# Deepening the cache-tile ring and moving some branch gates into the query/key store, with the SBUF layout and waits that go with it

A Trainium2 kernel in raw Bass, reviewed for correctness before it was run.

## The reference

~~~python
import jax, jax.numpy as jnp
from jax import lax
import numpy as np
D_MODEL = 1024
BATCH = 1
SEQ = 256
DEPTH = 2
DEC_BATCH = 8
DEC_SEQ = 8
PAST_LEN = 2048
PAGE_SIZE = 128
HEAD_DIM = 64
ROT_DIM = HEAD_DIM // 4
ROPE_THETA = 500000.0
DIL_PAIRS = ((128, 1), (512, 4), (2048, 16))
N_GROUPS_A = 3
HEADS_PER_GROUP_A = 4
A_OUT = HEADS_PER_GROUP_A * HEAD_DIM
N_HEADS_B = 8
N_KV_B = 2
GQA_B = N_HEADS_B // N_KV_B
WINDOW_B = 128
B_Q = N_HEADS_B * HEAD_DIM
B_KV = N_KV_B * HEAD_DIM
IN_COLS = N_GROUPS_A * 3 * A_OUT + B_Q + 2 * B_KV + 2 * D_MODEL
D_FF = ((8 * D_MODEL // 3 + 127) // 128) * 128
BLK = 128
NORM_EPS = 1e-6
NEG = -1e30
SCALE = HEAD_DIM ** -0.5
kernel_name = "hybrid_dilated_sinkgqa_macaron_decode_step"
def _rms(x, g):
    xf = x.astype(jnp.float32)
    y = xf * lax.rsqrt(jnp.mean(xf * xf, axis=-1, keepdims=True) + NORM_EPS)
    return (y * g.astype(jnp.float32)).astype(x.dtype)
def _swiglu(h, wg, wu, wd):
    return (jax.nn.silu(h @ wg) * (h @ wu)) @ wd
def _rope(x, pos):
    half = ROT_DIM // 2
    inv = ROPE_THETA ** (-(jnp.arange(half, dtype=jnp.float32) * 2.0 / ROT_DIM))
    ang = pos.astype(jnp.float32)[:, None] * inv[None, :]
    cos = jnp.cos(ang)[:, None, :]
    sin = jnp.sin(ang)[:, None, :]
    xr = x[..., :ROT_DIM].astype(jnp.float32)
    x1, x2 = xr[..., :half], xr[..., half:]
    rot = jnp.concatenate([x1 * cos - x2 * sin, x2 * cos + x1 * sin], axis=-1).astype(x.dtype)
    return jnp.concatenate([rot, x[..., ROT_DIM:]], axis=-1)
def _softmax_stats(s, valid):
    s = jnp.where(valid, s, NEG)
    m = jnp.max(s, axis=-1, keepdims=True)
    e = jnp.exp(s - m)
    den = jnp.sum(e, axis=-1, keepdims=True)
    return e / den, (m + jnp.log(den))[..., 0]
def _band_attn(q, k, v, n_back):
    N, L, Hk, G, Dh = q.shape
    nb = -(-L // BLK)
    Lp = nb * BLK
    pad = Lp - L
    qb = jnp.pad(q, ((0, 0), (0, pad), (0, 0), (0, 0), (0, 0))).reshape(N, nb, BLK, Hk, G, Dh)
    kp = jnp.pad(k, ((0, 0), (BLK, pad), (0, 0), (0, 0))).reshape(N, nb + 1, BLK, Hk, Dh)
    vp = jnp.pad(v, ((0, 0), (BLK, pad), (0, 0), (0, 0))).reshape(N, nb + 1, BLK, Hk, Dh)
    kw = jnp.concatenate([kp[:, :-1], kp[:, 1:]], axis=2)
    vw = jnp.concatenate([vp[:, :-1], vp[:, 1:]], axis=2)
    s = jnp.einsum('nbqhgd,nbkhd->nbhgqk', qb, kw, preferred_element_type=jnp.float32)
    b = jnp.arange(nb)[:, None, None]
    r = jnp.arange(BLK)[None, :, None]
    c = jnp.arange(2 * BLK)[None, None, :]
    dist = BLK + r - c
    valid = (dist >= 0) & (dist <= n_back) & ((b - 1) * BLK + c >= 0)
    p, lse = _softmax_stats(s, valid[None, :, None, None])
    o = jnp.einsum('nbhgqk,nbkhd->nbqhgd', p.astype(v.dtype), vw,
                   preferred_element_type=jnp.float32).astype(v.dtype)
    o = o.reshape(N, Lp, Hk, G, Dh)[:, :L]
    lse = lse.transpose(0, 1, 4, 2, 3).reshape(N, Lp, Hk, G)[:, :L]
    return o, lse
def _dilated_prompt(q, k, v, window, dil):
    N, L, H, Dh = q.shape
    Ls = L // dil
    def strided(x):
        return x.reshape(N, Ls, dil, H, Dh).transpose(0, 2, 1, 3, 4).reshape(N * dil, Ls, H, Dh)
    o, lse = _band_attn(strided(q)[:, :, :, None], strided(k), strided(v), window // dil)
    o = o[:, :, :, 0].reshape(N, dil, Ls, H, Dh).transpose(0, 2, 1, 3, 4).reshape(N, L, H, Dh)
    lse = lse[..., 0].reshape(N, dil, Ls, H).transpose(0, 2, 1, 3).reshape(N, L, H)
    return o, lse
def _dilated_sample(q, k_new, v_new, buf, window, dil):
    N, T, H, Dh = q.shape
    Lb = buf.shape[1]
    kc = jnp.concatenate([buf[:, :, 0], k_new], axis=1)
    vc = jnp.concatenate([buf[:, :, 1], v_new], axis=1)
    idx = Lb + jnp.arange(T)[:, None] - dil * jnp.arange(window // dil + 1)[None, :]
    valid = idx >= 0
    idxc = jnp.maximum(idx, 0)
    kg = kc[:, idxc]
    vg = vc[:, idxc]
    s = jnp.einsum('nthd,ntjhd->nhtj', q, kg, preferred_element_type=jnp.float32)
    p, lse = _softmax_stats(s, valid[None, None])
    o = jnp.einsum('nhtj,ntjhd->nthd', p.astype(vg.dtype), vg,
                   preferred_element_type=jnp.float32).astype(vg.dtype)
    keep = min(window, Lb + T)
    new_buf = jnp.concatenate([buf, jnp.stack([k_new, v_new], axis=2)], axis=1)[:, Lb + T - keep:]
    return o, lse.transpose(0, 2, 1), new_buf
def _window_sample(q, k_new, v_new, buf):
    T = q.shape[1]
    Lb = buf.shape[1]
    kc = jnp.concatenate([buf[:, :, 0], k_new], axis=1)
    vc = jnp.concatenate([buf[:, :, 1], v_new], axis=1)
    s = jnp.einsum('nthgd,nkhd->nhgtk', q, kc, preferred_element_type=jnp.float32)
    dist = Lb + jnp.arange(T)[:, None] - jnp.arange(Lb + T)[None, :]
    valid = (dist >= 0) & (dist < WINDOW_B)
    p, lse = _softmax_stats(s, valid[None, None, None])
    o = jnp.einsum('nhgtk,nkhd->nthgd', p.astype(vc.dtype), vc,
                   preferred_element_type=jnp.float32).astype(vc.dtype)
    keep = min(WINDOW_B, Lb + T)
    new_buf = jnp.concatenate([buf, jnp.stack([k_new, v_new], axis=2)], axis=1)[:, Lb + T - keep:]
    return o, lse.transpose(0, 3, 1, 2), new_buf
def _mixer_inputs(h, w_in, pos):
    N, L, _ = h.shape
    sizes = [A_OUT] * (3 * N_GROUPS_A) + [B_Q, B_KV, B_KV, D_MODEL, D_MODEL]
    cuts = [int(c) for c in np.cumsum(sizes)[:-1]]
    parts = jnp.split(h @ w_in, cuts, axis=-1)
    groups = []
    for g in range(N_GROUPS_A):
        q, k, v = (p.reshape(N, L, HEADS_PER_GROUP_A, HEAD_DIM) for p in parts[3 * g:3 * g + 3])
        groups.append((_rope(q, pos) * SCALE, _rope(k, pos), v))
    bq, bk, bv, ga, gb = parts[3 * N_GROUPS_A:]
    bq = (_rope(bq.reshape(N, L, N_HEADS_B, HEAD_DIM), pos) * SCALE).reshape(N, L, N_KV_B, GQA_B, HEAD_DIM)
    bk = _rope(bk.reshape(N, L, N_KV_B, HEAD_DIM), pos)
    bv = bv.reshape(N, L, N_KV_B, HEAD_DIM)
    return groups, bq, bk, bv, ga, gb
def _mixer_output(oa_list, la_list, ob, lb, ga, gb, sinks, w_ba, w_bb, w_out):
    N, L = ga.shape[:2]
    wts = jax.nn.softmax(jnp.stack(la_list, axis=0), axis=0)
    oa = jnp.sum(wts[..., None] * jnp.stack(oa_list, axis=0).astype(jnp.float32), axis=0)
    oa = oa.astype(ga.dtype).reshape(N, L, A_OUT)
    sink_scale = jax.nn.sigmoid(lb - sinks.reshape(N_KV_B, GQA_B).astype(jnp.float32))
    ob = (ob.astype(jnp.float32) * sink_scale[..., None]).astype(ga.dtype).reshape(N, L, B_Q)
    merged = jax.nn.sigmoid(ga) * (oa @ w_ba) + jax.nn.sigmoid(gb) * (ob @ w_bb)
    return merged @ w_out
def _mixer_prompt(h, w_in, sinks, w_ba, w_bb, w_out):
    L = h.shape[1]
    pos = jnp.arange(L)
    groups, bq, bk, bv, ga, gb = _mixer_inputs(h, w_in, pos)
    oa, la, bufs = [], [], []
    for (q, k, v), (window, dil) in zip(groups, DIL_PAIRS):
        o, lse = _dilated_prompt(q, k, v, window, dil)
        oa.append(o)
        la.append(lse)
        keep = min(window, L)
        bufs.append(jnp.stack([k[:, L - keep:], v[:, L - keep:]], axis=2))
    ob, lb = _band_attn(bq, bk, bv, WINDOW_B - 1)
    keep = min(WINDOW_B, L)
    bufs.append(jnp.stack([bk[:, L - keep:], bv[:, L - keep:]], axis=2))
    return _mixer_output(oa, la, ob, lb, ga, gb, sinks, w_ba, w_bb, w_out), bufs
def _mixer_sample(h, bufs_a, buf_b, w_in, sinks, w_ba, w_bb, w_out):
    T = h.shape[1]
    pos = PAST_LEN + jnp.arange(T)
    groups, bq, bk, bv, ga, gb = _mixer_inputs(h, w_in, pos)
    oa, la, new_bufs = [], [], []
    for (q, k, v), buf, (window, dil) in zip(groups, bufs_a, DIL_PAIRS):
        o, lse, nb = _dilated_sample(q, k, v, buf, window, dil)
        oa.append(o)
        la.append(lse)
        new_bufs.append(nb)
    ob, lb, nbb = _window_sample(bq, bk, bv, buf_b)
    new_bufs.append(nbb)
    return _mixer_output(oa, la, ob, lb, ga, gb, sinks, w_ba, w_bb, w_out), new_bufs
def setup_inputs(seed: int = 0) -> dict:
    key = jax.random.key(seed)
    ks = iter(jax.random.split(key, 24))
    f32 = jnp.float32
    def nrm(shape, scale):
        return jax.random.normal(next(ks), shape, f32) * scale
    def gain(shape):
        return 1.0 + 0.05 * jax.random.normal(next(ks), shape, f32)
    inp = {}
    inp["x_prompt"] = nrm((BATCH, SEQ, D_MODEL), 1.0)
    inp["x_sample"] = nrm((DEC_BATCH, DEC_SEQ, D_MODEL), 1.0)
    inp["cache_a1"] = nrm((DEPTH, DEC_BATCH, min(DIL_PAIRS[0][0], PAST_LEN), 2, HEADS_PER_GROUP_A, HEAD_DIM), 1.0)
    inp["cache_a2"] = nrm((DEPTH, DEC_BATCH, min(DIL_PAIRS[1][0], PAST_LEN), 2, HEADS_PER_GROUP_A, HEAD_DIM), 1.0)
    inp["cache_a3"] = nrm((DEPTH, DEC_BATCH, min(DIL_PAIRS[2][0], PAST_LEN), 2, HEADS_PER_GROUP_A, HEAD_DIM), 1.0)
    inp["cache_b"] = nrm((DEPTH, DEC_BATCH, min(WINDOW_B, PAST_LEN), 2, N_KV_B, HEAD_DIM), 1.0)
    inp["norm_ffn1"] = gain((DEPTH, D_MODEL))
    inp["ffn1_gate"] = nrm((DEPTH, D_MODEL, D_FF), D_MODEL ** -0.5)
    inp["ffn1_up"] = nrm((DEPTH, D_MODEL, D_FF), D_MODEL ** -0.5)
    inp["ffn1_down"] = nrm((DEPTH, D_FF, D_MODEL), D_FF ** -0.5)
    inp["norm_mix"] = gain((DEPTH, D_MODEL))
    inp["w_in"] = nrm((DEPTH, D_MODEL, IN_COLS), D_MODEL ** -0.5)
    inp["sinks"] = nrm((DEPTH, N_HEADS_B), 0.5)
    inp["w_branch_a"] = nrm((DEPTH, A_OUT, D_MODEL), A_OUT ** -0.5)
    inp["w_branch_b"] = nrm((DEPTH, B_Q, D_MODEL), B_Q ** -0.5)
    inp["w_out"] = nrm((DEPTH, D_MODEL, D_MODEL), D_MODEL ** -0.5)
    inp["norm_ffn2"] = gain((DEPTH, D_MODEL))
    inp["ffn2_gate"] = nrm((DEPTH, D_MODEL, D_FF), D_MODEL ** -0.5)
    inp["ffn2_up"] = nrm((DEPTH, D_MODEL, D_FF), D_MODEL ** -0.5)
    inp["ffn2_down"] = nrm((DEPTH, D_FF, D_MODEL), D_FF ** -0.5)
    inp["norm_final"] = gain((D_MODEL,))
    return inp
def reference(x_prompt, x_sample, cache_a1, cache_a2, cache_a3, cache_b,
              norm_ffn1, ffn1_gate, ffn1_up, ffn1_down,
              norm_mix, w_in, sinks, w_branch_a, w_branch_b, w_out,
              norm_ffn2, ffn2_gate, ffn2_up, ffn2_down, norm_final):
    xp, xs = x_prompt, x_sample
    pa1, pa2, pa3, pb = [], [], [], []
    sa1, sa2, sa3, sb = [], [], [], []
    for l in range(DEPTH):
        f1 = (ffn1_gate[l], ffn1_up[l], ffn1_down[l])
        f2 = (ffn2_gate[l], ffn2_up[l], ffn2_down[l])
        mw = (w_in[l], sinks[l], w_branch_a[l], w_branch_b[l], w_out[l])
        xp = xp + 0.5 * _swiglu(_rms(xp, norm_ffn1[l]), *f1)
        xs = xs + 0.5 * _swiglu(_rms(xs, norm_ffn1[l]), *f1)
        yp, bp = _mixer_prompt(_rms(xp, norm_mix[l]), *mw)
        ys, bs = _mixer_sample(_rms(xs, norm_mix[l]), (cache_a1[l], cache_a2[l], cache_a3[l]), cache_b[l], *mw)
        xp = xp + yp
        xs = xs + ys
        xp = xp + 0.5 * _swiglu(_rms(xp, norm_ffn2[l]), *f2)
        xs = xs + 0.5 * _swiglu(_rms(xs, norm_ffn2[l]), *f2)
        pa1.append(bp[0]); pa2.append(bp[1]); pa3.append(bp[2]); pb.append(bp[3])
        sa1.append(bs[0]); sa2.append(bs[1]); sa3.append(bs[2]); sb.append(bs[3])
    y_prompt = _rms(xp, norm_final)
    y_sample = _rms(xs, norm_final)
    return (y_prompt, y_sample,
            jnp.stack(pa1), jnp.stack(pa2), jnp.stack(pa3), jnp.stack(pb),
            jnp.stack(sa1), jnp.stack(sa2), jnp.stack(sa3), jnp.stack(sb))
_drawn_inputs = setup_inputs
def setup_inputs(seed=0):
    import zlib
    import numpy as np
    out = dict(_drawn_inputs(seed))
    spreads = {}
    factors = {'sinks': 8.0}
    for name, (base, spread) in spreads.items():
        noise = np.random.default_rng([zlib.crc32(name.encode()), seed]).standard_normal(out[name].shape)
        drawn = base * np.exp(spread * noise) if base else spread * noise
        out[name] = __import__('jax').numpy.asarray(drawn.astype(out[name].dtype))
    for name, factor in factors.items():
        out[name] = (out[name] * factor).astype(out[name].dtype)
    return out
~~~

## The kernel before

This version passed the check below.

Parts that the change does not touch are left out, as marked.

~~~python
from contextlib import ExitStack
import numpy as np
import concourse.bass as bass
from concourse import mybir
F32 = mybir.dt.float32
F32R = mybir.dt.float32r
ALU = mybir.AluOpType
ACT = mybir.ActivationFunctionType
P = 128
DEPTH = 2
D = 1024
SEQ = 256
NB, NT = 8, 8
TOK = SEQ + NB * NT
HD = 64
KD = D // P
F = ((8 * D // 3 + 127) // 128) * 128
KF = F // P
DILS = ((128, 1), (512, 4), (2048, 16))
NG = len(DILS)
SCALE = HD ** -0.5
EPS = 1e-6
NEG = -1e30
HALF = 32
CT = 13
WIN = 128
UT = 8
RAW = 4
RING = 4
DN_TILES = (6, 5, 6, 5)
DN_K0 = (0, 6, 11, 17)
BR_TILES = 6
W_OUT_AHEAD = 6
N_IN = 40
U_GU = (0, 132)
U_DN = (44, 176)
U_IN, U_BR, U_WO = 76, 116, 124
NU = 208
START_UNITS = (0, 3, 6, 7)
LOADS = (("x", 0), ("w", 0), ("x", 1), ("x", 2), ("w", 1), ("x", 3), ("w", 2), ("w", 3))
XPARTS = 4
R_GU, R_DN = (0, 68), (44, 112)
R_BR, R_WO = 52, 60
NR = 120
COLS = [("k", 3, 0), ("v", 3, 0)] + [("q", 3, c) for c in range(4)]
COLS += [("q", _g, _c) for _g in range(NG) for _c in range(2)]
COLS += [(_k, _g, _c) for _g in range(NG) for _k in "kv" for _c in range(2)]
COLS += [(_k, 0, _m) for _m in range(KD) for _k in ("ga", "gb")]
assert len(COLS) == N_IN
KV_UNITS = [u for u, c in enumerate(COLS) if c[0] in "kv"]
K_UNITS = [u for u in KV_UNITS if COLS[u][0] == "k"]
QK_UNITS = [u for u, c in enumerate(COLS) if c[0] in "qk"]
G_UNITS = [u for u, c in enumerate(COLS) if c[0] in ("ga", "gb")]
def qk_slot(kind, g, c):
    if g == 3:
        return 0 if kind == "k" else 1 + c
    return (5 if kind == "q" else 11) + 2 * g + c
def v_slot(g, c):
    return 6 if g == 3 else 2 * g + c
A_FIRST = 3
ITEMS = [("SB", h, 0) for h in range(2)] + [("B", c, t) for c in range(4) for t in range(2)]
_A = [("A", h, t) for h in range(4) for t in range(2)]
ITEMS += _A[:A_FIRST] + [("SA", h, 0) for h in range(2)] + _A[A_FIRST:]
NI = len(ITEMS)
SA0 = ITEMS.index(("SA", 0, 0))
NSC = NI - 2
KV_RING = 3
N_KV = 1 + 4 * CT
K_FULL = (0, CT, CT + 1)
N_QM = CT + 2
def mixer_steps():
    steps, unit_at, tile_at = [], [0], [1]
    def unit(with_tile=False):
        u = unit_at[0]
        if u == N_IN:
            return
        unit_at[0] += 1
        steps.append(("U", u))
        if with_tile and tile_at[0] < N_KV:
            INNER[u] = tile_at[0]
            tile()
        rows(u - 2)
        if u - 1 in G_UNITS:
            steps.append(("G", u - 1))
    def rows(u):
        if u in KV_UNITS and ("R", u) not in steps:
            steps.append(("R", u))
    def tile():
        n = tile_at[0]
        if n == N_KV or n == CT + 1 and ("Q", 1) in steps[-7:]:
            return
        tile_at[0] += 1
# ... lines 93 to 99 left out
    for p in range(NI + 2):
# ... lines 101 to 125 left out
        if 2 <= p:
            steps.append(("O", p - 2))
            if ITEMS[p - 2][0] != "SA":
                steps.append(("W", p - 2))
        if "f" in places:
            tile()
        if evacuated and ("X", SA0) not in steps:
            steps += [("X", SA0), ("W", SA0)]
    while tile_at[0] < N_KV:
        tile()
    steps.append(("Y", SA0 + 1))
    unit()
    steps += [("X", SA0 + 1), ("W", SA0 + 1)]
    while unit_at[0] < N_IN:
        unit()
    steps.append(("G", N_IN - 1))
    return steps
BEAT_TILES = [0] * 3 + [1, 2, 2, 2, 2, 2, 1] + [3, 4, 4, 5, 0] + [1, 4, 4, 4, 4, 4, 5]
TILE_PLACES = {0: "", 1: "f", 2: "bf", 3: "bef", 4: "bcef", 5: "abcef"}
INNER = {}
STEPS = mixer_steps()
OUT_ORDER = [n for _k, n in STEPS if _k == "W"]
def before(kind, step):
    return sum(k == kind for k, _ in STEPS[:STEPS.index(step)])
def cache_load_places():
    at, last = {}, 0
    for kind, n in STEPS:
        if kind == "U":
            last = n
        if kind in ("K", "V"):
            at[n] = last - (n in INNER.values())
        if (kind, n) == ("S", 1):
            at[0] = last
    return [8, 9, 10] + [min(at[n - KV_RING] + 7, 55) for n in range(KV_RING, N_KV)]
KV_PLACE = cache_load_places()
C_COS, C_SIN = 0, TOK
C_MA = 2 * TOK
C_MB = C_MA + NG * SEQ
C_SA = C_MB + SEQ
N_SA = NG * (P + HALF)
C_SB = C_SA + N_SA
N_SB = P + HALF
C_ID = C_SB + N_SB
N_C = C_ID + P
def constants():
    c = np.zeros((P, N_C), np.float32)
    rot = HD // 4
    half = rot // 2
    inv = np.float32(500000.0) ** (-(np.arange(half, dtype=np.float32) * np.float32(2.0) / np.float32(rot)))
    pos = np.concatenate([np.arange(SEQ), np.tile(2048 + np.arange(NT), NB)]).astype(np.float32)
    ang = (inv[:, None] * pos[None, :]).astype(np.float32)
    c[:, C_COS:C_COS + TOK] = 1.0
    for base in (0, HD):
        for part, sign in ((0, -1.0), (half, 1.0)):
            c[base + part:base + part + half, C_COS:C_COS + TOK] = np.cos(ang)
# ... lines 181 to 200 left out
BK_KV = 2
BK_ROWS = 6
BK_S = 3
BK_T = 5
BK_O = 7
BK_DN = 4
BK_WO = 5
BK_BR = ((0, 1), (3, 4))
def build(nc, a):
    ctx = ExitStack()
    with ctx:
        def sb(name, shape, dt=F32, where=ctx):
            return where.enter_context(nc.sbuf_tensor(name, shape, dt))
        def sem(name):
            return ctx.enter_context(nc.semaphore(name))
        const = sb("const", [P, N_C])
        ones = sb("ones", [P, P])
        eps = sb("eps", [P, 1])
        gains = sb("gains", [P, 3 * DEPTH + 1, KD])
        sinks = sb("sinks", [P, DEPTH, 10])
        x = sb("x", [P, KD, TOK])
        zs = sb("zs", [P, 2, TOK])
        xhi = sb("xhi", [P, KD, TOK], F32R)
        xlo = sb("xlo", [P, KD, TOK], F32R)
        sq = sb("sq", [P, 2, TOK])
        ssq = sb("ssq", [P, TOK])
        rms = sb("rms", [P, TOK])
        rinv = sb("rinv", [P, TOK])
        raw = sb("raw", [P, RAW, UT * P])
        whi = sb("whi", [P, RING, UT * P], F32R)
        wlo = sb("wlo", [P, RING, UT * P], F32R)
        with ExitStack() as ffn:
            act_hi = sb("act_hi", [P, KF, TOK], F32R, ffn)
            act_lo = sb("act_lo", [P, KF, TOK], F32R, ffn)
            gate_s = sb("gate_s", [P, 2, TOK], F32, ffn)
            up_s = sb("up_s", [P, 2, TOK], F32, ffn)
        gate = sb("gate", [P, 2 * KD, TOK])
        ohi = sb("ohi", [P, BR_TILES, TOK], F32R)
        olo = sb("olo", [P, BR_TILES, TOK], F32R)
        with ExitStack() as att:
            kvc = sb("kvc", [P, KV_RING, NB * P], F32, att)
            vb = sb("vb", [P, NB, P], F32, att)
            qk = sb("qk", [P, 17, TOK], F32, att)
            vtok = sb("vtok", [P, 2, 7 * P], F32, att)
            vnew = sb("vnew", [HALF, 2, 7 * P], F32, att)
            kst = sb("kst", [P, 2, 3 * P], F32, att)
            qm_mem = sb("qm_mem", [P, 2 * 4 * CT * HALF], F32, att)
            e = sb("e", [P, 2, NG * SEQ], F32, att)
            pts = sb("pts", [P, 2, NG * SEQ], F32, att)
            ptn = sb("ptn", [HALF, 2, NG * P], F32, att)
            sts = sb("sts", [P, N_SA], F32, att)
            osb = sb("osb", [P, 2 * P], F32, att)
            t1 = sb("t1", [P, 2, TOK], F32, att)
            cosr = sb("cosr", [P, TOK], F32, att)
            sinr = sb("sinr", [P, TOK], F32, att)
            mx = sb("mx", [P, 2, 2], F32, att)
            nmx = sb("nmx", [P, 2, 2], F32, att)
            den = sb("den", [P, 2, 2], F32, att)
            esk = sb("esk", [P, 2, 2], F32, att)
            rden = sb("rden", [P, 2, 2], F32, att)
        with ExitStack() as out_mem:
            mhi = sb("mhi", [P, KD, TOK], F32R, out_mem)
            mlo = sb("mlo", [P, KD, TOK], F32R, out_mem)
            ma = sb("ma", [P, 2, TOK], F32, out_mem)
            mb = sb("mb", [P, 2, TOK], F32, out_mem)
        qm = qm_mem[:, 0:4 * N_QM * 6 * NT].rearrange("p (b j n) -> p b j n", b=4, j=N_QM)
        sh = sq[:, 0, :]
        pm = qm_mem[:, :].rearrange("p (f b i n) -> p f b i n", f=2, b=4, i=CT)
        ps = ctx.enter_context(nc.psum_tensor("ps", [P, 8, 512], F32))
# ... lines 270 to 302 left out
        v_out = sem("v_out")
        gtanh_done = sem("gtanh_done")
        gate_ready = sem("gate_ready")
        vb_in = sem("vb_in")
        kvc_in = [sem(f"kvc_in{s}") for s in range(KV_RING)]
        kvc_used = sem("kvc_used")
        qb_done = sem("qb_done")
        sts_done = sem("sts_done")
        osb_done = sem("osb_done")
        s_scores = sem("s_scores")
        s_max = sem("s_max")
        s_masked = sem("s_masked")
        s_exp = sem("s_exp")
        s_den = sem("s_den")
        s_rden = sem("s_rden")
        s_norm = sem("s_norm")
        s_pt = sem("s_pt")
        s_pts = sem("s_pts")
        s_new = sem("s_new")
        s_pv = sem("s_pv")
        s_ohi = sem("s_ohi")
        s_olo = sem("s_olo")
        mab_done = sem("mab_done")
        mhi_done = sem("mhi_done")
        mlo_done = sem("mlo_done")
        y_done = sem("y_done")
        copy_out = sem("copy_out")
        y_out = sem("y_out")
        block = ctx.enter_context(nc.Block())
        ident = const[:, C_ID:C_ID + P]
        def at(v):
            return bass.ds(v, 1)
        def plain(eng):
            eng.sem_inc(passed, 1)
        def segments(i):
            kind, _, t = ITEMS[i]
            return {"B": (P * (t + 1), 2), "A": (NG * P * (t + 1), 1), "SB": (N_SB, 2), "SA": (N_SA, 1)}[kind]
        def out_place(i, o):
            kind, h, t = ITEMS[i]
            if kind == "B":
                return o[:, 2 + h, t * P:(t + 1) * P], ps[:, BK_O, 0:P]
            if kind == "A":
                r = slice(HD * (h % 2), HD * (h % 2 + 1))
                return o[r, h // 2, t * P:(t + 1) * P], ps[r, BK_O, 0:P]
            s0 = SEQ + HALF * h
            return (o[:, 2:6, s0:s0 + HALF].rearrange("p c (b n) -> p b c n", b=4),
                    ps[:, BK_O, 0:P].rearrange("p (b c n) -> p b c n", b=4, c=4))
        def out_halves(half, hh, o):
            r = slice(HD * hh, HD * (hh + 1))
            s0 = SEQ + HALF * half
            src = ps[r, BK_O, 0:2 * (P + 2 * NT)].rearrange("p (c n) -> p c n", c=2)[:, :, 0:P]
            src = src.rearrange("p c (b x) -> p c b x", b=4)[:, :, :, NT * hh:NT * (hh + 1)]
            return o[r, 0:2, s0:s0 + HALF].rearrange("p c (b n) -> p c b n", b=4), src
        def skips_first_rows(u):
            kind, g, _ = COLS[u]
            return kind == "k" and g in (0, 3)
# ... lines 359 to 361 left out
        def wait_slot_used(eng, L, n):
            m = n - 2
            if m >= 0 and ITEMS[m][0] == "SA":
                eng.wait_ge(s_new, L * 2 + m - SA0 + 1)
            elif m >= 0:
                eng.wait_ge(s_pv, L * NI + OUT_ORDER.index(m) + 1)
        def score_number(n):
            return n if n < SA0 else n - 2
        def kvc_wait(eng, L, n):
            s = n % KV_RING
            per_layer = (N_KV - s + KV_RING - 1) // KV_RING
            eng.wait_ge(kvc_in[s], (L * per_layer + n // KV_RING + 1) * 16)
        def strided(ap, offset, dims):
            return bass.AP(tensor=ap.tensor, offset=ap.offset + offset, ap=[list(ap.ap[0])] + [list(d) for d in dims])
        @block.sync
        def _(sp):
# ... lines 378 to 445 left out
            def mixer_loads(L):
                w_in, w_br, w_out = a["w_in"], a["w_branch"], a["w_out"]
                for v in range(N_IN + 2 * KD):
# ... lines 449 to 457 left out
                    for n in range(N_KV):
                        if KV_PLACE[n] == v:
# ... lines 460 to 465 left out
                            if n >= KV_RING:
                                sp.wait_ge(kvc_used, L * N_KV + n - KV_RING + 1)
                            sp.dma_start(kvc[:, n % KV_RING, :], one(src)).then_inc(kvc_in[n % KV_RING], 16)
                    for n, u in enumerate(KV_UNITS):
                        if u + 8 == v:
                            store_kv(L, n)
                    if 14 <= v < 22:
# ... lines 473 to 477 left out
                        sp.dma_start(to[at(L), rows, :, :].rearrange("l k b n -> (l k) b n"),
                                     src[at(L), rows, :, :].rearrange("l k b n -> (l k) b n")).then_inc(copy_out, 16)
                sp.wait_ge(v_out, (L + 1) * (7 * 48))
                plain(sp)
# ... lines 482 to 511 left out
        def _(pe):
# ... lines 513 to 565 left out
            def mixer_products(L):
                def scores(i):
# ... lines 568 to 589 left out
                    else:
# ... lines 591 to 600 left out
                        for j in range(2):
                            r = slice(HD * j, HD * (j + 1))
                            for b in range(4):
                                t0 = P * h + HALF * b
                                mm = pe.matmul(ps[HALF * b:HALF * (b + 1), BK_S + j, P:P + HALF],
                                               sts[r, t0:t0 + HALF], qk[r, 0, new], start=True, stop=True)
                    mm.then_inc(s_scores, 1)
                def transposes(i):
                    kind, h, t = ITEMS[i]
# ... lines 610 to 626 left out
                def values(i):
                    kind, h, t = ITEMS[i]
                    pe.wait_ge(s_pts, L * NI + i + 1)
                    if kind != "SA" and i >= 1:
                        pe.wait_ge(s_olo, L * NI + OUT_ORDER.index(i))
                    pb, nb = pts[:, i % 2, :], ptn[:, i % 2, :]
                    if kind == "B":
# ... lines 634 to 714 left out
                def output_rows(i):
                    pe.wait_ge(osb_done, L * 2 + ITEMS[i][1] + 1)
                    pe.wait_ge(s_olo, L * NI + OUT_ORDER.index(i))
                    for c in range(2):
                        mm = pe.transpose(ps[:, BK_O, c * P:(c + 1) * P], osb[:, c * P:(c + 1) * P], ident)
                    mm.then_inc(s_pv, 1)
                def token_rows(u):
                    n = KV_UNITS.index(u)
                    if COLS[u][0] == "k":
                        src = qk[:, qk_slot(*COLS[u]), :]
                        pe.wait_ge(rope_done, L * 17 + QK_UNITS.index(u) + 1)
                    else:
                        src = t1[:, u % 2, :]
# ... lines 728 to 807 left out
        def _(act):
# ... lines 809 to 824 left out
            def round_x(norm, m, slot):
                nc.scalar.activation(chunk(xhi, m), chunk(x, m), ACT.Copy, scale=gain(norm, m)).then_inc(xhi_done, 1)
                act.wait_ge(ssq_done, norm * (KD + 1) + m)
                plain(act)
# ... lines 829 to 859 left out
            def mixer_act(L):
                act.wait_ge(const_in, 32)
                for kind, n in STEPS:
                    if kind == "U":
# ... lines 864 to 866 left out
                        if n >= 2:
                            act.wait_ge(t1_done, L * N_IN + n - 1)
                            if n - 2 in QK_UNITS:
                                act.wait_ge(shuf_done, L * 17 + QK_UNITS.index(n - 2) + 1)
                        nc.scalar.activation(zs[:, n % 2, :], ps[:, n % 2, 0:TOK], ACT.Copy).then_inc(zs_done, 1)
                        round_unit(L, U_IN + 4, 0, 0, n, UT if n + 4 < N_IN else BR_TILES)
                    elif kind == "R":
                        g, c = COLS[n][1:]
                        act.wait_ge(kvt_done, L * 14 + KV_UNITS.index(n) + 1)
                        if COLS[n][0] == "k":
                            nk = K_UNITS.index(n)
                            if nk >= 2:
                                tot = (4 * 32, 3 * 32)[nk % 2]
                                act.wait_ge(kst_out[nk % 2], L * tot + 32 * (nk // 2))
                            to, new = kst[:, nk % 2, 0:2 * P], kst[0:NB * NT, nk % 2, 2 * P:3 * P]
                            t0 = P if skips_first_rows(n) else 0
                            nc.scalar.activation(to[:, t0:2 * P], ps[:, BK_ROWS, t0:2 * P], ACT.Copy)
                            nc.scalar.activation(new, ps[0:NB * NT, BK_ROWS, 2 * P:3 * P], ACT.Copy)\
                                .then_inc(kvtok_done, 1)
                        else:
                            v0 = v_slot(g, c) * P
                            nc.scalar.activation(vtok[:, :, v0:v0 + P],
                                                 ps[:, BK_ROWS, 0:2 * P].rearrange("p (t f) -> p t f", t=2), ACT.Copy)
                            nc.scalar.activation(vnew[:, :, v0:v0 + P],
                                                 ps[0:HALF, BK_ROWS, 2 * P:4 * P].rearrange("p (t f) -> p t f", t=2),
                                                 ACT.Copy).then_inc(kvtok_done, 1)
                    elif kind == "G":
                        k = G_UNITS.index(n)
                        act.wait_ge(t1_done, L * N_IN + n + 1)
                        nc.scalar.activation(gate[:, k, :], t1[:, n % 2, :], ACT.Tanh, scale=0.5).then_inc(gtanh_done, 1)
                    elif kind == "S":
                        what, h, t = ITEMS[n]
                        w, segs = segments(n)
                        act.wait_ge(s_masked, L * NI + n + 1)
                        for j in range(segs):
                            mm = nc.scalar.activation(e[:, n % 2, j * w:(j + 1) * w], e[:, n % 2, j * w:(j + 1) * w],
                                                      ACT.Exp, bias=nmx[:, n % 2, j:j + 1], scale=SCALE,
                                                      accum_out=den[:, n % 2, j:j + 1])
                            if segs == 2:
                                col = h + 4 * j if what == "B" else 8 + j
                                sink = sinks[:, at(L), col:col + 1].rearrange("p o n -> p (o n)")
                                mm = nc.scalar.activation(esk[:, n % 2, j:j + 1], nmx[:, n % 2, j:j + 1], ACT.Exp,
                                                          bias=sink)
                        mm.then_inc(s_exp, 1)
                    elif kind == "T":
                        what, h, t = ITEMS[n]
                        act.wait_ge(s_pt, L * NI + n + 1)
                        wait_slot_used(act, L, n)
                        if what in ("A", "B"):
                            w = (NG if what == "A" else 2) * (t + 1) * P
                        else:
# ... lines 918 to 937 left out
                    elif kind == "E":
                        act.wait_ge(kvc_used, L * N_KV + 1 + CT)
                        nc.scalar.activation(sts[:, :], ps[:, BK_KV, 0:N_SA], ACT.Copy).then_inc(sts_done, 1)
                    elif kind == "Y":
                        act.wait_ge(kvc_used, L * N_KV + 1 + (3 + ITEMS[n][1]) * CT)
                        if ITEMS[n][1] == 1:
                            act.wait_ge(s_pv, L * NI + OUT_ORDER.index(SA0) + 1)
                        f0 = 2 * P * ITEMS[n][1]
                        nc.scalar.activation(osb[:, :], ps[:, BK_KV, f0:f0 + 2 * P], ACT.Copy).then_inc(osb_done, 1)
                    elif kind == "W":
                        act.wait_ge(s_pv, L * NI + OUT_ORDER.index(n) + 1)
                        if ITEMS[n][0] == "SA":
                            for hh in range(2):
# ... lines 951 to 956 left out
                for m in range(KD):
                    round_unit(L, U_BR + 4, 0, 0, m, BR_TILES if m < 4 else UT)
                    act.wait_ge(mab_done, L * KD + m + 1)
                    nc.scalar.activation(mhi[:, m, :], ma[:, m % 2, :], ACT.Copy).then_inc(mhi_done, 1)
                for m in range(KD):
                    round_unit(L, U_WO + 4, 0, 0, m, UT)
# ... lines 963 to 977 left out
        def _(dve):
# ... lines 979 to 985 left out
            def gain(norm, m):
                if isinstance(norm, int) and isinstance(m, int):
                    return gains[:, norm, m:m + 1]
                g = gains[:, :, :].rearrange("p n k -> p (n k)")
                return g[:, at(norm * KD + m)]
            def rest_x(norm, m):
                dve.wait_ge(xhi_done, norm * KD + m + 1)
                nc.vector.scalar_tensor_tensor(chunk(xlo, m), chunk(x, m), gain(norm, m), chunk(xhi, m).bitcast(F32),
                                               ALU.mult, ALU.subtract).then_inc(xs_ready, 1)
            def invert(n):
                dve.wait_ge(rms_done, n + 1)
                nc.vector.reciprocal(rinv[:, :], rms[:, :]).then_inc(rinv_ready, 1)
                dve.wait_ge(rinv_ready, n + 1)
            def add_to_x(L, bank, m, result, factor):
                nc.vector.scalar_tensor_tensor(chunk(x, m), ps[:, bank, 0:TOK], factor, chunk(x, m),
                                               ALU.mult, ALU.add).then_inc(taken, 1)
                dve.wait_ge(taken, L * NR + result + RING + 1)
            def ffn_vec(L, f):
                def gate_up(i, first, tiles):
                    if first:
                        invert(L * 3 + 2 * f)
                    for s in range(4):
                        dve.wait_ge(unit_used, L * NU + i * 4 + U_GU[f] + s + RING + 1)
                        if s % 2 == 0:
                            dve.wait_ge(actlo_done, L * 2 * KF + i * 2 + f * KF + s // 2 + 1)
                        nc.vector.tensor_tensor((gate_s, up_s)[s % 2][:, s // 2, :], ps[:, s, 0:TOK], rinv[:, :],
                                                ALU.mult).then_inc(taken, 1)
                        rest_unit(L, U_GU[f] + 4, i, 4, s, tiles[s])
                def down(i, tail):
                    norm = L * 3 + 1 + 2 * f
                    for o in range(2):
                        for s in range(4):
                            if s == 3:
                                dve.wait_ge(unit_used, L * NU + i * 8 + U_DN[f] + 4 * o + s + RING + 1)
                                add_to_x(L, BK_DN + o, i * 2 + o, i * 2 + R_DN[f] + o, 0.5)
                            rest_unit(L, U_DN[f] + 4, i, 8, 4 * o + s,
                                      UT if o == 1 and tail == "next" else DN_TILES[s])
                        rest_x(norm, i * 2 + o)
                gate_up(0, True, (UT,) * 4)
                with dve.Fori(1, KF // 2 - 1) as i:
                    gate_up(i, False, (UT,) * 4)
                gate_up(KF // 2 - 1, False, DN_TILES)
                with dve.Fori(0, KD // 2 - 1) as i:
                    down(i, "same")
                down(KD // 2 - 1, "next")
            def mixer_vec(L):
                dve.wait_ge(const_in, 32)
                def finish_gate(k):
                    dve.wait_ge(gtanh_done, L * 16 + k + 1)
                    nc.vector.tensor_scalar(gate[:, k, :], gate[:, k, :], 0.5, 0.5, ALU.mult, ALU.add)\
                        .then_inc(gate_ready, 1)
                shuffle = [p + 8 if p < 8 else p - 8 if p < 16 else p for p in range(32)]
                for kind, n in STEPS:
                    b = n % 2
                    if kind == "U":
                        if n == 0:
                            invert(L * 3 + 1)
                            nc.vector.tensor_tensor(cosr[:, :], const[:, C_COS:C_COS + TOK], rinv[:, :], ALU.mult)\
                                .then_inc(tabs_ready, 1)
                            nc.vector.tensor_tensor(sinr[:, :], const[:, C_SIN:C_SIN + TOK], rinv[:, :], ALU.mult)\
                                .then_inc(tabs_ready, 1)
                        if n in QK_UNITS:
                            k = QK_UNITS.index(n)
                            dve.wait_ge(zs_done, L * N_IN + n + 1)
                            if k >= 1:
                                dve.wait_ge(rope_done, L * 17 + k)
                            plain(dve)
                            nc.vector.stream_shuffle(sh[:, :], zs[:, b, :], shuffle).then_inc(shuf_done, 1)
                            dve.wait_ge(shuf_done, L * 17 + k + 1)
                            if k == 0:
                                dve.wait_ge(tabs_ready, L * 2 + 2)
                            nc.vector.tensor_tensor(sh[:, :], sh[:, :], sinr[:, :], ALU.mult).then_inc(shs_done, 1)
                            dve.wait_ge(shs_done, L * 17 + k + 1)
                            dve.wait_ge(t1_done, L * N_IN + n + 1)
                            nc.vector.tensor_tensor(qk[:, qk_slot(*COLS[n]), :], t1[:, b, :], sh[:, :], ALU.add)\
                                .then_inc(rope_done, 1)
                            if COLS[n] == ("q", 3, 3):
                                dve.wait_ge(rope_done, L * 17 + k + 1)
                                nc.vector.tensor_copy(
                                    sts[:, 0:NB * HALF].rearrange("p (b c n) -> p b c n", b=NB, c=4),
                                    qk[:, 1:5, SEQ:TOK].rearrange("p c (b n) -> p b c n", b=NB)).then_inc(qb_done, 1)
                        rest_unit(L, U_IN + 4, 0, 0, n, UT if n + 4 < N_IN else BR_TILES)
                    elif kind == "Q":
# ... lines 1069 to 1071 left out
                        else:
                            dve.wait_ge(kvc_used, L * N_KV + 1 + CT)
                        new = slice(SEQ + HALF * n, SEQ + HALF * (n + 1))
                        step_b, step_j = N_QM * 6 * NT, 6 * NT
                        for c in range(2):
                            for hh in range(2):
# ... lines 1078 to 1080 left out
                                for g in range(NG):
                                    src = qk[r, qk_slot("q", g, c), new]
                                    nc.vector.tensor_copy(qm[r, :, K_FULL[g], f0:f0 + NT],
                                                          src.rearrange("p (b n) -> p b n", b=4))
# ... lines 1085 to 1094 left out
                    elif kind == "S":
                        what, h, t = ITEMS[n]
                        w, segs = segments(n)
                        if what != "SA":
                            dve.wait_ge(s_scores, L * NSC + score_number(n) + 1)
                        elif h == 0:
                            dve.wait_ge(sts_done, L + 1)
                        else:
                            dve.wait_ge(kvc_used, L * N_KV + 1 + 2 * CT)
                        if n >= 2:
                            dve.wait_ge(s_pt, L * NI + n - 1)
                        plain(dve)
                        flat = ps[:, BK_S:BK_S + 2, :].rearrange("p b n -> p (b n)")
                        for j in range(segs):
# ... lines 1109 to 1119 left out
                            if what == "SA":
                                src = sts[:, 0:w] if h == 0 else ps[:, BK_KV, 0:w]
                            mm = nc.vector.tensor_tensor_reduce(out=to, in0=src, in1=mask, scale=1.0, scalar=-3e38,
                                                                op0=ALU.add, op1=ALU.max,
                                                                accum_out=mx[:, b, j:j + 1])
                        mm.then_inc(s_max, 1)
                        dve.wait_ge(s_max, L * NI + n + 1)
                        nc.vector.tensor_scalar(nmx[:, b, 0:segs], mx[:, b, 0:segs], -SCALE, None, ALU.mult)\
                            .then_inc(s_masked, 1)
                    elif kind == "N":
                        w, segs = segments(n)
                        dve.wait_ge(s_exp, L * NI + n + 1)
                        if segs == 2:
                            nc.vector.tensor_tensor(den[:, b, :], den[:, b, :], esk[:, b, :], ALU.add)\
                                .then_inc(s_den, 1)
                            dve.wait_ge(s_den, L * 10 + n + 1)
                        nc.vector.reciprocal(rden[:, b, 0:segs], den[:, b, 0:segs]).then_inc(s_rden, 1)
                        dve.wait_ge(s_rden, L * NI + n + 1)
                        for j in range(segs):
                            part = e[:, b, j * w:(j + 1) * w]
                            mm = nc.vector.tensor_scalar(part, part, rden[:, b, j:j + 1], None, ALU.mult)
                        mm.then_inc(s_norm, 1)
                    elif kind == "W":
                        dve.wait_ge(s_ohi, L * NI + OUT_ORDER.index(n) + 1)
                        pairs = []
                        if ITEMS[n][0] == "SA":
                            pairs = [(out_halves(ITEMS[n][1], hh, olo), out_halves(ITEMS[n][1], hh, ohi)[0])
                                     for hh in range(2)]
                        else:
                            pairs = [(out_place(n, olo), out_place(n, ohi)[0])]
                        for (to, src), hi in pairs:
                            mm = nc.vector.tensor_tensor(to, src, hi.bitcast(F32), ALU.subtract)
                        mm.then_inc(s_olo, 1)
                for m in range(KD):
                    ba, bb = BK_BR[m % 2]
                    dve.wait_ge(unit_used, L * NU + U_BR + m + RING + 1)
                    dve.wait_ge(gate_ready, L * 16 + 2 * m + 2)
                    if m >= 2:
                        dve.wait_ge(mlo_done, L * KD + m - 1)
                    nc.vector.tensor_tensor(ma[:, m % 2, :], ps[:, ba, 0:TOK], gate[:, 2 * m, :], ALU.mult)
                    nc.vector.tensor_tensor(mb[:, m % 2, :], ps[:, bb, 0:TOK], gate[:, 2 * m + 1, :], ALU.mult)\
                        .then_inc(taken, 1)
                    rest_unit(L, U_BR + 4, 0, 0, m, BR_TILES if m < 4 else UT)
                    if m in (2, 4):
                        finish_gate(13 + m // 2)
                for m in range(KD):
                    dve.wait_ge(unit_used, L * NU + U_WO + m + RING + 1)
                    add_to_x(L, BK_WO + m % 2, m, R_WO + m, 1.0)
                    rest_unit(L, U_WO + 4, 0, 0, m, UT)
                    rest_x(L * 3 + 2, m)
            dve.sem_inc(wlo_done, RAW)
            dve.sem_inc(unit_used, RING)
            dve.sem_inc(taken, RING)
            dve.sem_inc(actlo_done, 2)
            nc.vector.memset(ones[:, :], 1.0).then_inc(set_up, 1)
            nc.vector.memset(eps[:, :], EPS).then_inc(set_up, 1)
            dve.wait_ge(gains_in, 16)
            dve.wait_ge(x_in[0], 16)
            for m in range(KD):
                dve.wait_ge(x_in[m * XPARTS // KD], 16)
                rest_x(0, m)
                if m in START_UNITS:
                    rest_unit(0, 0, 0, 0, START_UNITS.index(m), UT)
            for L in range(DEPTH):
                ffn_vec(L, 0)
# ... lines 1185 to 1189 left out
            for m in range(KD):
                nc.vector.scalar_tensor_tensor(x[:, m, :], x[:, m, :], gain(3 * DEPTH, m), rinv[:, :],
                                               ALU.mult, ALU.mult).then_inc(y_done, 1)
        @block.gpsimd
        def _(pool):
            def chunk(t, m):
                return t[:, m, :] if isinstance(m, int) else t[:, at(m), :].rearrange("p o n -> p (o n)")
            def clear_squares(norm, first=False):
                if not first:
# ... lines 1199 to 1201 left out
            def add_squares(norm, m, slot):
                pool.wait_ge(ssq_done, norm * (KD + 1) + m + 1)
                pool.wait_ge(sq_done, norm * KD + m + 1)
                nc.gpsimd.tensor_tensor(ssq[:, :], ssq[:, :], sq[:, slot, :], ALU.add).then_inc(ssq_done, 1)
            def ffn_pool(L, f):
                with pool.Fori(0, KF // 2) as i:
# ... lines 1208 to 1221 left out
            def mixer_pool(L):
# ... lines 1223 to 1226 left out
                for kind, n in STEPS:
                    if kind == "K" and n == 2 * CT:
                        pool.wait_ge(kvc_used, L * N_KV + 1 + 2 * CT)
                        plain(pool)
                        nc.gpsimd.memset(qm_mem[:, :], 0.0).then_inc(pm_zero, 1)
# ... lines 1232 to 1235 left out
                    if n >= 2:
                        before = COLS[n - 2][0]
                        if n - 2 in QK_UNITS:
                            pool.wait_ge(rope_done, L * 17 + QK_UNITS.index(n - 2) + 1)
                        elif before == "v":
                            pool.wait_ge(kvt_done, L * 14 + KV_UNITS.index(n - 2) + 1)
                        else:
                            pool.wait_ge(gtanh_done, L * 16 + G_UNITS.index(n - 2) + 1)
                    by = cosr if what in "qk" else rinv
                    nc.gpsimd.tensor_tensor(t1[:, n % 2, :], zs[:, n % 2, :], by[:, :], ALU.mult).then_inc(t1_done, 1)
                norm = L * 3 + 2
                for m in range(KD):
# ... lines 1248 to 1271 left out
def lay_out(inputs):
# ... lines 1273 to 1278 left out
    rows = np.tile(np.repeat(s.reshape(DEPTH, 2, 4), NT, axis=2), 4)
# ... lines 1280 to 1309 left out
_OUTS = {"y": (P, KD, TOK)}
# ... lines 1311 to 1313 left out
def kernel(**inputs):
# ... lines 1315 to 1318 left out
    aps = {n: nc.dram_tensor(f"in_{n}", v.shape, mybir.dt.from_np(v.dtype), kind="ExternalInput").ap() for n, v in arrays.items()}
    for n, shape in _OUTS.items():
        aps[n] = nc.dram_tensor(f"out_{n}", shape, F32, kind="ExternalOutput").ap()
# ... lines 1322 to 1327 left out
~~~

## The change

The change gives the cache stream a fourth ring slot, so that key and value tiles can be fetched further ahead of the tensor engine. The extra 4096 bytes per partition are paid for by shrinking the gate buffer by five entries. Those five gates are stored in `qk` slots 0 to 4, which hold the group-3 key and queries and are dead once the last "B" scores are made. A new wait on `s_scores` keeps the first gate's tanh from overwriting them too early.

~~~diff
--- before.py
+++ after.py
@@ -62,10 +62,12 @@
 _A = [("A", h, t) for h in range(4) for t in range(2)]
 ITEMS += _A[:A_FIRST] + [("SA", h, 0) for h in range(2)] + _A[A_FIRST:]
 NI = len(ITEMS)
 SA0 = ITEMS.index(("SA", 0, 0))
+LAST_B = ITEMS.index(("B", 3, 1))
 NSC = NI - 2
-KV_RING = 3
+KV_RING = 4
+QK_GATES = 5
 N_KV = 1 + 4 * CT
 K_FULL = (0, CT, CT + 1)
 N_QM = CT + 2
 def mixer_steps():
@@ -155,9 +157,9 @@
         if kind in ("K", "V"):
             at[n] = last - (n in INNER.values())
         if (kind, n) == ("S", 1):
             at[0] = last
-    return [8, 9, 10] + [min(at[n - KV_RING] + 7, 55) for n in range(KV_RING, N_KV)]
+    return [8, 9, 10, 11] + [min(at[n - KV_RING] + 7, 55) for n in range(KV_RING, N_KV)]
 KV_PLACE = cache_load_places()
 C_COS, C_SIN = 0, TOK
 C_MA = 2 * TOK
 C_MB = C_MA + NG * SEQ
@@ -233,9 +235,9 @@
             act_hi = sb("act_hi", [P, KF, TOK], F32R, ffn)
             act_lo = sb("act_lo", [P, KF, TOK], F32R, ffn)
             gate_s = sb("gate_s", [P, 2, TOK], F32, ffn)
             up_s = sb("up_s", [P, 2, TOK], F32, ffn)
-        gate = sb("gate", [P, 2 * KD, TOK])
+        gate_mem = sb("gate", [P, 2 * KD - QK_GATES, TOK])
         ohi = sb("ohi", [P, BR_TILES, TOK], F32R)
         olo = sb("olo", [P, BR_TILES, TOK], F32R)
         with ExitStack() as att:
             kvc = sb("kvc", [P, KV_RING, NB * P], F32, att)
@@ -333,8 +335,10 @@
         def at(v):
             return bass.ds(v, 1)
         def plain(eng):
             eng.sem_inc(passed, 1)
+        def gate(k):
+            return qk[:, k, :] if k < QK_GATES else gate_mem[:, k - QK_GATES, :]
         def segments(i):
             kind, _, t = ITEMS[i]
             return {"B": (P * (t + 1), 2), "A": (NG * P * (t + 1), 1), "SB": (N_SB, 2), "SA": (N_SA, 1)}[kind]
         def out_place(i, o):
@@ -892,9 +896,11 @@
                                                  ACT.Copy).then_inc(kvtok_done, 1)
                     elif kind == "G":
                         k = G_UNITS.index(n)
                         act.wait_ge(t1_done, L * N_IN + n + 1)
-                        nc.scalar.activation(gate[:, k, :], t1[:, n % 2, :], ACT.Tanh, scale=0.5).then_inc(gtanh_done, 1)
+                        if k == 0:
+                            act.wait_ge(s_scores, L * NSC + score_number(LAST_B) + 1)
+                        nc.scalar.activation(gate(k), t1[:, n % 2, :], ACT.Tanh, scale=0.5).then_inc(gtanh_done, 1)
                     elif kind == "S":
                         what, h, t = ITEMS[n]
                         w, segs = segments(n)
                         act.wait_ge(s_masked, L * NI + n + 1)
@@ -1031,9 +1037,9 @@
             def mixer_vec(L):
                 dve.wait_ge(const_in, 32)
                 def finish_gate(k):
                     dve.wait_ge(gtanh_done, L * 16 + k + 1)
-                    nc.vector.tensor_scalar(gate[:, k, :], gate[:, k, :], 0.5, 0.5, ALU.mult, ALU.add)\
+                    nc.vector.tensor_scalar(gate(k), gate(k), 0.5, 0.5, ALU.mult, ALU.add)\
                         .then_inc(gate_ready, 1)
                 shuffle = [p + 8 if p < 8 else p - 8 if p < 16 else p for p in range(32)]
                 for kind, n in STEPS:
                     b = n % 2
@@ -1155,10 +1161,10 @@
                     dve.wait_ge(unit_used, L * NU + U_BR + m + RING + 1)
                     dve.wait_ge(gate_ready, L * 16 + 2 * m + 2)
                     if m >= 2:
                         dve.wait_ge(mlo_done, L * KD + m - 1)
-                    nc.vector.tensor_tensor(ma[:, m % 2, :], ps[:, ba, 0:TOK], gate[:, 2 * m, :], ALU.mult)
-                    nc.vector.tensor_tensor(mb[:, m % 2, :], ps[:, bb, 0:TOK], gate[:, 2 * m + 1, :], ALU.mult)\
+                    nc.vector.tensor_tensor(ma[:, m % 2, :], ps[:, ba, 0:TOK], gate(2 * m), ALU.mult)
+                    nc.vector.tensor_tensor(mb[:, m % 2, :], ps[:, bb, 0:TOK], gate(2 * m + 1), ALU.mult)\
                         .then_inc(taken, 1)
                     rest_unit(L, U_BR + 4, 0, 0, m, BR_TILES if m < 4 else UT)
                     if m in (2, 4):
                         finish_gate(13 + m // 2)
~~~

## The check

The check is the build for the chip, then a run in the instruction-level simulator with its race detector on. The run must end, and the outputs must be finite and agree with the reference within bounds. The ways it can end:

A. it passes
B. a data race: two accesses to the same memory (SBUF, PSUM or DRAM) that nothing orders, a PSUM bank conflict among them
C. a semaphore race: a wait that different increments can meet, or an increment or clear that is not ordered with a wait and can change what the wait sees
D. deadlock or hang: instructions wait on each other for ever, whether the build finds the cycle, the simulator stops, or the run times out
E. NaN or inf turns up in an output or on the way
F. wrong values: finite, but they differ from the reference by more than the check allows
G. a read of memory that was never written or still holds another tile's data, or an access out of bounds
H. the build refuses the kernel: no space, an operand or instruction that the hardware rules do not allow, or a check of the builder such as low-precision accumulation
I. the chip stops the program with an error

## The review, before the run

**Space.** One `TOK` row is 320 × 4 = 1280 bytes per partition. `kvc` grows from 12288 to 16384 bytes, and the gate buffer shrinks by 5 × 1280 = 6400. The peak falls by 2304 bytes, so the build should still find room.

**Ring counts.** `per_layer` follows `KV_RING`. With `N_KV` = 53 the slots get 14, 13, 13 and 13 loads, 53 in all. Reuse waits `kvc_used >= L * N_KV + n - KV_RING + 1`, which is still correct. Tile 3 is placed at 11. Tile 4 goes at `at[0] + 7`, which should be at least 12, because the first scores need units 0 to 5. Order within each slot holds. By v = 8 the raw-ring reuse already implies that the FFN products have finished with `act_lo`, so the fourth slot is as safe as the others.

**Old contents of `qk` slots 0 to 4.** Readers are the B scores, the SB scores on slot 0, the token rows of unit 0 and the vector copy into `sts`. `LAST_B` is 9, below `SA0` = 13, so the wait is for `L * NSC + 10` on a semaphore that only PE raises. PE order and `qb_done` should cover the other readers. Gate units start at 24, so the first "G" step should follow the last B score. Lines that would prove this are not shown, so a small risk of a hang remains.

**Gates after `att` is closed (least trust).** `out_mem` is allocated after the `att` stack is released, so `mhi`, `mlo`, `ma` and `mb` reuse the start of `att`. The offsets from that common base, assuming allocation towards higher addresses, are:

- `kvc` 0–16384, `vb` 16384–20480, `qk` from 20480.
- `mhi` 0–10240, `mlo` 10240–20480, `ma` 20480–23040, `mb` 23040–25600.

So `ma[:, 0]` and `ma[:, 1]` are `qk` slots 0 and 1, and `mb[:, 0]` and `mb[:, 1]` are slots 2 and 3. Those slots now hold gates 0 to 3, which stay live until the branch merge. The separate gate buffer used before had no such overlap.

Trace the merge:

- m = 0: `ma[:, 0]` is computed from `gate(0)` in place, which is harmless. `mb[:, 0]` is computed from `gate(1)` and written over slot 2, which is `gate(2)`.
- m = 1: `ma[:, 1]` is computed from `gate(2)`, which now holds the m = 0 branch-B product. `mb[:, 1]` works in place on `gate(3)`.
- m = 2: `gate(4)` is at 25600, just past `mb`. Later gates are in `gate_mem`.

Thus chunk 1 of branch A is multiplied by the wrong tensor. The error then spreads through `w_out` into x.

**Is the overwrite ordered with the read?** Both are vector instructions. The `mb` write raises `taken`, and the vector engine does not wait on it before m = 1. It waits for `unit_used` of branch unit 1 and for `gate_ready`, which counts finished gates. Unit 1 uses the other pair in `BK_BR`, so PE has no evident reason to wait for m = 0's `taken`. The `mlo_done` wait starts at m = 2. The `rest_unit` at m = 0 depends on an ACT rounding issued before ACT's `mab_done` wait.

The Trainium skill's "VectorE: DVE Perf Modes" page says the drain does not make a same-engine read-after-write safe. This kernel waits on its own semaphores for such pairs elsewhere, for example `dve.wait_ge(s_max, ...)` and `dve.wait_ge(shs_done, ...)`. The race detector should therefore report the pair before the outputs are compared. If it accepts same-engine order, the values are wrong.

**Remaining doubts.** A downward allocator would put `ma` and `mb` over slots 13 to 16, and the change would pass. Shapes and dtypes are unchanged, all slots are written before use, and nothing new can produce NaN.

A 11%, B 54%, C 2%, D 5%, E 1%, F 23%, G 2%, H 1%, I 1%

Forecast: B

## The result

The version read memory that it had not written, or went out of bounds.

~~~text
RuntimeError: Attempt to read data for sbuf tensor qk (id: 31) accessed memory that's potentially conflicting with
  - mb (line 215, 
~~~

## The repair

A later version passed the same check. Against the failing version:

~~~diff
--- before.py
+++ after.py
@@ -236,23 +236,23 @@
             act_lo = sb("act_lo", [P, KF, TOK], F32R, ffn)
             gate_s = sb("gate_s", [P, 2, TOK], F32, ffn)
             up_s = sb("up_s", [P, 2, TOK], F32, ffn)
         gate_mem = sb("gate", [P, 2 * KD - QK_GATES, TOK])
         ohi = sb("ohi", [P, BR_TILES, TOK], F32R)
         olo = sb("olo", [P, BR_TILES, TOK], F32R)
         with ExitStack() as att:
             kvc = sb("kvc", [P, KV_RING, NB * P], F32, att)
             vb = sb("vb", [P, NB, P], F32, att)
+            qm_mem = sb("qm_mem", [P, 2 * 4 * CT * HALF], F32, att)
             qk = sb("qk", [P, 17, TOK], F32, att)
             vtok = sb("vtok", [P, 2, 7 * P], F32, att)
             vnew = sb("vnew", [HALF, 2, 7 * P], F32, att)
             kst = sb("kst", [P, 2, 3 * P], F32, att)
-            qm_mem = sb("qm_mem", [P, 2 * 4 * CT * HALF], F32, att)
             e = sb("e", [P, 2, NG * SEQ], F32, att)
             pts = sb("pts", [P, 2, NG * SEQ], F32, att)
             ptn = sb("ptn", [HALF, 2, NG * P], F32, att)
             sts = sb("sts", [P, N_SA], F32, att)
             osb = sb("osb", [P, 2 * P], F32, att)
             t1 = sb("t1", [P, 2, TOK], F32, att)
             cosr = sb("cosr", [P, TOK], F32, att)
             sinr = sb("sinr", [P, TOK], F32, att)
             mx = sb("mx", [P, 2, 2], F32, att)
~~~

## Which parts matter

Each of these was run through the same check:

- only the part of the repair at lines 245 to 245 (from `qk = sb("qk", [P, 17, TOK], F32, att)`) of the failing version: was refused by the build ("ValueError: Tensor name 'qm_mem' already used (TensorDebugInfo(tensor_name='qm_mem', format='NC', shape=VecI64([128, 3328]))) /   line 1329, in kernel: build(nc, aps) /   line 250, in build: qm_mem = sb("qm_mem", [P, 2 * 4 * CT * HALF], F32, att)")

## Why

The fault is lifetime. `gate(k)` returns `qk[:, k, :] if k < QK_GATES`, so five gates now live in `qk`. `qk` is allocated inside `with ExitStack() as att:`, which is closed before `out_mem` is opened. `mhi`, `mlo`, `ma` and `mb` then take the same bytes from the start of `att`, while the gates are still wanted by the branch merge.

**Offsets.** A row of `TOK` floats is 1280 bytes per partition. Counting from the common base and allocating upwards:

- `kvc` takes 0–16384, `vb` 16384–20480, and `qk` starts at 20480.
- `mhi` takes 0–10240, `mlo` 10240–20480, `ma` 20480–23040, `mb` 23040–25600.

So `ma[:, 0]` and `ma[:, 1]` are `qk` slots 0 and 1, and `mb[:, 0]` and `mb[:, 1]` are slots 2 and 3. Slot 4 starts at 25600 and is clear.

**Events in the merge loop of the first layer.**

1. At m = 0, `ma[:, 0]` is made from `gate(0)`, which is read before the write over it.
2. `mb[:, 0]` is then made from `gate(1)`. Slot 1 has not been overwritten yet, but the write lands on slot 2, which holds `gate(2)`.
3. At m = 1, `gate(2 * m)` is `gate(2)`. This read goes through `qk`, while the bytes were last written through `mb`.

That fits the message, which reports a read of `qk` conflicting with `mb`. By these offsets slot 2 meets `mb[:, 0]` alone. Counting lines back from `qk` at 245, line 215 is the `return where.enter_context(...)` inside the helper `sb`. It is the place where the SBUF buffers are allocated, and not the faulty access.

The earlier version also laid `out_mem` over part of `qk`. That was harmless because nothing in `qk` was read during the merge, and the gates had a buffer of their own outside `att`.

**The repair.** It moves `qm_mem` from after `kst` to before `qk`. `qm_mem` is 3328 floats, or 13312 bytes, so it takes 20480–33792 and `qk` now starts at 33792. `out_mem` still ends at 25600, so `ma` and `mb` fall on `qm_mem`. The last shown uses of `qm_mem` belong to the cached-tile work, which the final "Y" step waits for through `kvc_used`. The final sample output follows it, and both engines handle that output before the merge.

This is a cure and not a silenced check: the gates' bytes are no longer overwritten before they are read. The total size of `att` is unchanged.

Both edited lines belong to the one move, and no line of the repair is unrelated. The run with only the inserted line was refused with "Tensor name 'qm_mem' already used", because the old declaration was still there. That shows the deletion is needed with the insertion and says nothing about the fault. The deletion alone was not run.

**Not settled.** The message is cut after "line 215,", so the failing instruction is not printed and trip m = 1 is counted from the code. The evidence also does not show whether the race detector would have reported the same pair had the ownership check not stopped the run. Placing the five gates in higher `qk` slots, whose own readers (the "A" scores among them) would have to be checked first, might also work; this was not run.

## On a chip

Yes. By the code's layout the `mb` write at m = 0 destroys `gate(2)`, so on a chip, which has no such ownership check, chunk 1 of branch A would be multiplied by finite but wrong numbers with nothing to report it. This rests on the kernel's allocation order and the message's naming of `qk` and `mb`; no chip run is shown.

## The review in hindsight

The review named the cause, the bytes and the trip: "`mb[:, 0]` is computed from `gate(1)` and written over slot 2, which is `gate(2)`", then read at m = 1. It correctly found the m = 0 use of `ma[:, 0]` in place to be harmless, which fits a message that names `mb`. It chose another letter, with B at 54% and G at 2%.

The step that went wrong is "The race detector should therefore report the pair before the outputs are compared." For the overlap it argued for a race or wrong values, and closed the third way with "all slots are written before use". It had said that slot 2 then holds the branch-B product, but it did not ask whether a read through `qk` of bytes last written through `mb` would itself be refused.

The code and the list of endings showed this before any run. `gate(2 * m)` reads through `qk`, whose `att` context has closed, and the review itself had just shown `mb` written over those bytes. A read of memory that holds another buffer's data is case G as worded, and the code issues the `mb` write before the read. The long argument about `taken` and `unit_used` bore on the race and not on this check.

## What to carry to other kernels

When data moves into a buffer that is described as dead, check how long the buffer's allocation lasts as well as when its old contents die. If its context closes before the last read of the new data, lay out each context that shares its bytes, byte by byte, and find what lands on it. An overlap that was harmless in a passing version can become a fault once something live is stored there. A read through one handle of bytes last written through another can be refused by the simulator itself, so count that outcome apart from a race or wrong values.
